# A change to a kernel

A Trainium2 kernel in raw Bass. Each change is traced through the code before it is run; then its result is given, and at the end why.

## The inputs

From the reference program:

~~~python
D_MODEL = 1024
BATCH = 1
SEQ = 512
DEPTH = 1
CHUNK = 64
N_MEM = 256
EPS = 1e-6
A_HEADS = 16
A_KV_HEADS = 2
A_HEAD_DIM = 64
A_GROUP = A_HEADS // A_KV_HEADS
WINDOW = 128
WIN_CHUNKS = WINDOW // CHUNK
KEY_SPAN = WIN_CHUNKS * CHUNK
REL_BUCKETS = 32
REL_MAX_DIST = WINDOW
X_HEADS = 4
X_HEAD_DIM = 128
POOL_WINDOWS = (2, 4, 8, 16)
POOL_GROUPS = len(POOL_WINDOWS)
POOL_GROUP_DIM = 128
POOL_WIDTH = POOL_GROUPS * POOL_GROUP_DIM
N_BRANCH = 3
D_FF = -(-8 * D_MODEL // 768) * 256
A_Q = A_HEADS * A_HEAD_DIM
A_KV = A_KV_HEADS * A_HEAD_DIM
X_Q = X_HEADS * X_HEAD_DIM
IN_COLS = A_Q + 2 * A_KV + X_Q + POOL_WIDTH + N_BRANCH * D_MODEL
kernel_name = "hybrid_swa_sink_pool_memxattn_block"
_drawn_inputs = setup_inputs
def setup_inputs(seed: int = 0) -> dict:
    key = jax.random.key(seed)
    ks = jax.random.split(key, 24)
    f32 = jnp.float32
    def nrm(k, shape, fan_in):
        return jax.random.normal(k, shape, f32) * (fan_in ** -0.5)
    def gain(k, shape):
        return jnp.ones(shape, f32) + 0.02 * jax.random.normal(k, shape, f32)
    L = DEPTH
    return {
        "x": jax.random.normal(ks[0], (BATCH, SEQ, D_MODEL), f32),
        "mem": jax.random.normal(ks[1], (BATCH, N_MEM, D_MODEL), f32),
        "norm_mix_pre": gain(ks[2], (L, D_MODEL)),
        "norm_mix_post": gain(ks[3], (L, D_MODEL)),
        "norm_mem": gain(ks[4], (L, D_MODEL)),
        "w_in": nrm(ks[5], (L, D_MODEL, IN_COLS), D_MODEL),
        "rel_bias": 0.1 * jax.random.normal(ks[6], (REL_BUCKETS, A_HEADS), f32),
        "attn_sinks": 0.5 * jax.random.normal(ks[7], (L, A_HEADS), f32),
        "w_mem_kv": nrm(ks[8], (L, D_MODEL, 2 * X_Q), D_MODEL),
        "w_pool_map": nrm(ks[9], (L, POOL_GROUPS, POOL_GROUP_DIM, POOL_GROUP_DIM), POOL_GROUP_DIM),
        "pool_scale": gain(ks[10], (L, POOL_WIDTH)),
        "w_branch_a": nrm(ks[11], (L, A_Q, D_MODEL), A_Q),
        "w_branch_x": nrm(ks[12], (L, X_Q, D_MODEL), X_Q),
        "w_branch_p": nrm(ks[13], (L, POOL_WIDTH, D_MODEL), POOL_WIDTH),
        "w_out": nrm(ks[14], (L, D_MODEL, D_MODEL), D_MODEL),
        "norm_ffn_pre": gain(ks[15], (L, D_MODEL)),
        "norm_ffn_post": gain(ks[16], (L, D_MODEL)),
        "w_ffn_gate": nrm(ks[17], (L, D_MODEL, D_FF), D_MODEL),
        "w_ffn_up": nrm(ks[18], (L, D_MODEL, D_FF), D_MODEL),
        "w_ffn_down": nrm(ks[19], (L, D_FF, D_MODEL), D_FF),
    }
def setup_inputs(seed=0):
    import zlib
    import numpy as np
    out = dict(_drawn_inputs(seed))
    spreads = {}
    factors = {'norm_mix_pre': 3.073,
     'norm_mix_post': 3.653,
     'norm_mem': 8.0,
     'rel_bias': 14.997,
     'attn_sinks': 64.0,
     'pool_scale': 9.841,
     'norm_ffn_pre': 3.447,
     'norm_ffn_post': 51.976}
    for name, (base, spread) in spreads.items():
        noise = np.random.default_rng([zlib.crc32(name.encode()), seed]).standard_normal(out[name].shape)
        drawn = base * np.exp(spread * noise) if base else spread * noise
        out[name] = __import__('jax').numpy.asarray(drawn.astype(out[name].dtype))
    for name, factor in factors.items():
        out[name] = (out[name] * factor).astype(out[name].dtype)
    return out
~~~

## The kernel

This version passes the check below. Parts that the changes do not touch are left out, as marked.

~~~python
import math
from contextlib import ExitStack
import numpy as np
import concourse.bass as bass
from concourse import mybir
F32 = mybir.dt.float32
F32R = mybir.dt.float32r
BF16 = mybir.dt.bfloat16
ALU = mybir.AluOpType
ACT = mybir.ActivationFunctionType
AX_X = mybir.AxisListType.X
P = 128
SEQ, D, N_MEM = 512, 1024, 256
TT, MT, KT = SEQ // P, N_MEM // P, D // P
CHUNK = 64
NC_ = SEQ // CHUNK
A_HEADS, HD, GROUPS = 16, 64, 2
KEYS = 2 * CHUNK
X_HEADS = 4
# ... lines 20 to 23 left out
EPS = 1e-6
# ... lines 25 to 30 left out
PIN_COL = QX_COL + X_HEADS * P
GATE_COL = PIN_COL + 4 * P
A_UNITS = GROUPS * NC_
X_UNITS = X_HEADS * 2
# ... lines 35 to 42 stand in the diff
    nb, n = REL_BUCKETS // 2, np.abs(rel)
    exact = nb // 2
    large = exact + (np.log(np.maximum(n, 1) / exact) / np.log(KEYS / exact) * (nb - exact)).astype(np.int32)
    ids = (rel > 0) * nb + np.where(n < exact, n, np.minimum(large, nb - 1))
# ... lines 47 to 53 stand in the diff
    steps += [[("pin", g)] for g in range(4)]
    def gates(jp):
        return [[("gate", 6 * jp + 2 * b + i)] for b in range(3) for i in range(2)]
    def merge(jp):
        a = [[("a", 2 * jp)], [("a", 2 * jp + 1)]]
# ... lines 59 to 64 stand in the diff
    n = len(steps)
    stream = [("step", s) for s in range(n)]
    for c, at in ((1, n - 2), (0, n - 6)):
        stream[at:at] = [("out", 2 * c), ("out", 2 * c + 1)]
    stream += [("out", k) for k in range(4, KT)]
# ... lines 70 to 76 stand in the diff
    NS = len(steps)
    tiles = [t for s in steps for t in s]
    tile_no = {t: n for n, t in enumerate(tiles)}
# ... lines 80 to 89 stand in the diff
    def row_bcast(v, n=D):
        return ap(v, 0, [[0, P], [1, n]])
    BASE = 16512
    def sb(name, kb, shape, dt=F32):
        return nc.alloc_sbuf_tensor_at(name, shape, dt, offset=BASE + int(kb * KB))
    raw = [sb(f"raw{i}", 8 * i, [P, 2, 1024]) for i in range(2)]
# ... lines 96 to 98 left out
    hT_hi, hT_lo = sb("hT_hi", 40, [P, KT, SEQ], F32R), sb("hT_lo", 56, [P, KT, SEQ], F32R)
    memT_hi, memT_lo = sb("memT_hi", 72, [P, KT, N_MEM], F32R), sb("memT_lo", 80, [P, KT, N_MEM], F32R)
    gates = sb("gates", 72, [P, 12, SEQ])
    k_dup = sb("k_dup", 96, [P, GROUPS, CHUNK + SEQ])
    v_c = sb("v_c", 100.5, [P, NC_, P])
    bias = sb("bias", 104.5, [P, GROUPS, 4, KEYS])
    mv = sb("mv", 108.5, [P, MT, X_HEADS, P])
    probs = [sb(f"probs{i}", 112.5 + 2 * i, [P, 4, P]) for i in range(2)]
    probsT = sb("probsT", 116.5, [P, 4, P])
    pooled = [sb(f"pooled{i}", 118.5 + 2.0625 * i, [P, PAD + SEQ]) for i in range(4)]
    vT = sb("vT", 118.5, [P, CHUNK + SEQ])
# ... lines 110 to 118 stand in the diff
    op_hi, op_lo = sb("op_hi", 176, [P, 4, SEQ], F32R), sb("op_lo", 184, [P, 4, SEQ], F32R)
    mvT = sb("mvT", 176, [P, X_HEADS, N_MEM])
# ... lines 121 to 124 left out
    mk = sb("mk", 200, [P, X_HEADS, N_MEM])
# ... lines 126 to 140 left out
    wd_hi = [sb(f"wd_hi{k}", a, [P, D], F32R) for k, a in enumerate(down_at)]
    wd_lo = [sb(f"wd_lo{k}", a + 4, [P, D], F32R) for k, a in enumerate(down_at)]
# ... lines 143 to 149 stand in the diff
        small_at[0] += 32 * math.ceil(4 * int(np.prod(shape[1:])) / 32) / KB
        return t
    sink = small("sink", [P, GROUPS, 4])
# ... lines 153 to 158 stand in the diff
    row_max = [small(f"row_max{i}", [P, 4]) for i in range(2)]
    neg_max = [small(f"neg_max{i}", [P, 4]) for i in range(2)]
    sink_gap = [small(f"sink_gap{i}", [P, 4]) for i in range(2)]
    row_sum = [small(f"row_sum{i}", [P, 4]) for i in range(2)]
    denom = [small(f"denom{i}", [P, 4]) for i in range(2)]
# ... lines 164 to 170 stand in the diff
        pair = [ctx.enter_context(nc.psum_tensor(f"pair{i}", [P, 2, SEQ], F32)) for i in range(4)]
        def bk(i):
            return pair[i // 2][:, i % 2, :]
        def row_bank(t, h):
            return bk(2 * PAIR_OF[t] + h)
        scores = pair[2]
# ... lines 177 to 183 stand in the diff
        rel_loaded, rel_built, rel_saved, bias_loaded = (sem(n) for n in ("rel_loaded", "rel_built", "rel_saved", "bias_loaded"))
        smalls_loaded = sem("smalls_loaded")
# ... lines 186 to 192 stand in the diff
        scores_full, scores_read, neg_max_ready, exps_done = (sem(n) for n in ("scores_full", "scores_read", "neg_max_ready", "exps_done"))
        probs_ready, probs_turned, probsT_ready = (sem(n) for n in ("probs_ready", "probs_turned", "probsT_ready"))
        o_full, o_hi_done, o_split = sem("o_full"), sem("o_hi_done"), sem("o_split")
        pool_diff_ready, map_hi_done = sem("pool_diff_ready"), sem("map_hi_done")
        sigmoid_ready, mixed_ready, mrg_hi_done, mrg_split = (sem(n) for n in ("sigmoid_ready", "mixed_ready", "mrg_hi_done", "mrg_split"))
        out_full, rows_gained, x1_ready = sem("out_full"), sem("rows_gained"), sem("x1_ready")
        ffn_full, silu_ready, prod_ready, f_hi_done, f_split = (sem(n) for n in ("ffn_full", "silu_ready", "prod_ready", "f_hi_done", "f_split"))
        down_used, down_full, result_ready, stored = (sem(n) for n in ("down_used", "down_full", "result_ready", "stored"))
# ... lines 201 to 205 left out
        def chunk_halves(first):
            kind, n = first
            if kind in ("out", "down"):
                w = w_out if kind == "out" else w_down
                return [w[P * (n + i):P * (n + i + 1), :] for i in range(2)]
            if kind == "ffn":
                v, col = (gate_v, up_v)[(n // 2) % 2], 2 * P * (n // 4)
            else:
                t, i = steps[n][0]
                if t == "p":
                    return [v[:, :, P * i:P * i + 2 * P] for v in (wp_v, wx_v)]
                if t == "mem":
                    v, col = w_mem_v, P * i
                elif t == "a":
                    v, col = wa_v, P * i
                elif t == "gate":
                    v, col = w_in_v, GATE_COL + D * (i % 6 // 2) + 2 * P * (i // 6)
                else:
                    v, col = w_in_v, {"k": K_COL, "q": 0, "qx": QX_COL, "pin": PIN_COL}[t] + P * i
            return [v[:, 4 * h:4 * h + 4, col:col + 2 * P] for h in range(2)]
        def raw_view(s):
            r = raw[s // 2 % 2]
            if stream[s][0] in ("out", "down"):
                return r[:, s % 2, :]
            return r[:, :, :].rearrange("p a (k c) -> p (a k) c", c=2 * P)[:, :, P * (s % 2):P * (s % 2) + P]
        def split_at(s):
            kind, n = stream[s]
            if kind == "step":
                return w_hi[n % 3][:, :, :], w_lo[n % 3][:, :, :]
            if kind == "ffn":
                return w_hi[n % 4][:, :, :], w_lo[n % 4][:, :, :]
            if kind == "out":
                return wo_hi[n][:, :], wo_lo[n][:, :]
            return wd_hi[n % ND][:, :], wd_lo[n % ND][:, :]
        def wait_split_free(eng, s):
            kind, n = stream[s]
            if kind == "step" and n >= 3:
                eng.wait_ge(tile_full, step_end[n - 3])
            elif kind == "out" and n < 4:
                eng.wait_ge(tile_full, tile_no[("gate", 23)] + 1)
            elif kind == "out":
                eng.wait_ge(tile_full, len(tiles))
                eng.wait_ge(mrg_split, KT)
            elif kind == "ffn" and n < 3:
                eng.wait_ge(tile_full, len(tiles))
            elif kind == "ffn" and n == 3:
                eng.wait_ge(out_full, TT)
            elif kind == "down" and n == 0:
                eng.wait_ge(rows_turned, E_V + 2 * TT)
            elif kind == "down" and n < 4:
                eng.wait_ge(ffn_full, 2 * FT - 4 + n)
            elif kind == "down" and n < ND:
# ... lines 258 to 266 stand in the diff
            eng.wait_ge(weights_hi, s + 1)
            hi, lo = split_at(s)
            eng.tensor_tensor(lo, raw_view(s), hi.bitcast(F32), ALU.subtract).then_inc(weights_split, 1)
# ... lines 270 to 275 left out
        def o_at(u, hi):
            kind, a, b = unit_of(u)
            if kind == "a":
                return (oa_hi if hi else oa_lo)[:, 4 * a:4 * a + 4, CHUNK * b:CHUNK * b + CHUNK]
            return (ox_hi if hi else ox_lo)[:, a, 2 * P * b:2 * P * b + 2 * P]
        def o_psum(u):
# ... lines 282 to 296 stand in the diff
            return t[:, bass.ds(n, 1), :].rearrange("p a b -> p (a b)")
        block = ctx.enter_context(nc.Block())
# ... lines 299 to 324 stand in the diff
            sp.dma_start(rel_dram, rel_row[:, :]).then_inc(rel_saved, 16)
            for i in range(4 * GROUPS):
                if i % 3 == 0:
                    load_chunk(6 + i // 3)
                if i == 0:
                    sp.wait_ge(rel_saved, 16)
# ... lines 331 to 338 left out
            sp.wait_ge(tile_full, len(tiles))
            for t in range(TT):
                sp.dma_start(x1[:, t, :], x[P * t:P * t + P, :]).then_inc(x_again[t], 16)
            sp.dma_start(g_post_b[:, :], row_bcast(g_mix_post)).then_inc(gain_loaded["post"], 16)
            sp.dma_start(g_ffn_pre_b[:, :], row_bcast(g_ffn_pre)).then_inc(gain_loaded["ffn_pre"], 16)
            for c in range(FFN0 // 2, FFN0 // 2 + 2):
                load_chunk(c)
            with sp.Fori(1, FT // 2) as f:
                for j, v in enumerate((gate_v, up_v)):
                    c = FFN0 // 2 + j
                    sp.wait_ge(weights_split, 2 * c - 2 + 4 * f)
                    for h in range(2):
                        sp.dma_start(raw[c % 2][:, h, :].rearrange("p (k n) -> p k n", k=4),
                                     v[:, 4 * h:4 * h + 4, bass.ds(2 * P * f, 2 * P)]).then_inc(raw_in[c % 2], 16)
            sp.wait_ge(x1_ready, TT)
            sp.dma_start(g_post_b[:, :], row_bcast(g_ffn_post)).then_inc(gain_loaded["ffn_post"], 16)
            for c in range(at_stream[("down", 0)] // 2, chunks):
                load_chunk(c)
            for t in range(TT):
                for h in range(2):
                    sp.wait_ge(result_ready, 2 * t + h + 1)
                    sp.dma_start(out[P * t:P * t + P, 512 * h:512 * h + 512], x1[:, t, 512 * h:512 * h + 512])\
                      .then_inc(stored, 16)
            sp.wait_ge(stored, 32 * TT)
# ... lines 363 to 369 stand in the diff
            pool.wait_ge(pool_chain, 1)
            pool.affine_select(out=ident[:, :], in_=ident[:, :], compare_op=ALU.not_equal, fill=1.0, base=0,
# ... lines 372 to 376 left out
            def link(ins):
                chain[0] += 1
                ins.then_inc(pool_chain, 1)
                pool.wait_ge(pool_chain, chain[0])
            def inverse_rms(n):
                c = norm_part[n]
                pool.wait_ge(squares_summed, c + 1)
                link(pool.tensor_scalar(meansq[:, n:n + 1], part_meansq[:, c:c + 1], 1.0, EPS, ALU.mult, ALU.add))
                if norm_parts[n] == 2:
                    pool.wait_ge(squares_summed, c + 2)
# ... lines 387 to 393 stand in the diff
                pool.memset(pooled[i][:, 0:PAD], 0.0).then_inc(pads_ready, 1)
            pool.wait_ge(pads_ready, 6)
            for g, w in enumerate(POOL_WINDOWS):
                src = pooled[g % 2]
                pool.wait_ge(tile_copied, copied_no[("pin", g)])
                if g >= 1:
                    pool.wait_ge(tile_full, tile_no[("map", g - 1)] + 1)
# ... lines 401 to 408 left out
                pool.tensor_tensor(diff[:, PAD:], diff[:, PAD:], src[:, PAD:], ALU.subtract).then_inc(pool_diff_ready, 1)
            for n in range(NORM_MIX, NORM_MIX + 3 * TT):
                inverse_rms(n)
        def diff_at(g):
# ... lines 413 to 418 stand in the diff
            act.activation(warm[:, :], minus_half[:, :], ACT.Square).then_inc(warmed, 1)
            def mean_square(src, n, scratch, h=0):
                c = norm_part[n] + h
                act.activation(scratch, src, ACT.Square, scale=1.0 / math.sqrt(D),
                               accum_out=part_meansq[:, c:c + 1]).then_inc(squares_summed, 1)
                act.wait_ge(squares_summed, c + 1)
            def turn_hi(e):
                act.wait_ge(rows_turned, e + 1)
                act.activation(turned_at(e, True), as4(bk(4 + e % 4)), ACT.Copy).then_inc(turned_hi, 1)
            def probsT_copy(u):
# ... lines 429 to 431 left out
                act.activation(probsT[:, :, :], as4(bk(6)), ACT.Copy).then_inc(probsT_ready, 1)
# ... lines 433 to 449 left out
            def o_hi(u):
                act.wait_ge(o_full, u + 1)
                act.activation(o_at(u, True), o_psum(u), ACT.Copy).then_inc(o_hi_done, 1)
            def take(t):
                kind, i = t
                n = tile_no[t]
# ... lines 456 to 463 stand in the diff
                        for half in range(2):
                            ins = act.activation(k_dup[64 * half:64 * half + 64, g, CHUNK:],
                                                 src[64 * g:64 * g + 64, :], ACT.Copy)
                    ins.then_inc(tile_copied, 1)
                elif kind == "v":
                    act.activation(vT[:, CHUNK:], src, ACT.Copy).then_inc(tile_copied, 1)
                elif kind == "q":
                    act.activation(q[:, i // 2, :, i % 2, :], src.rearrange("p (c t) -> p c t", c=NC_), ACT.Copy)\
                        .then_inc(tile_copied, 1)
                elif kind == "qx":
                    act.activation(qx[:, i, :], src, ACT.Copy).then_inc(tile_copied, 1)
                elif kind == "pin":
# ... lines 476 to 478 left out
                    act.activation(pooled[i % 2][:, PAD:], src, ACT.Copy).then_inc(tile_copied, 1)
                elif kind == "gate":
                    if i >= 12:
                        act.wait_ge(mrg_split, 2 * (i // 6) - 2)
                    act.activation(gates[:, i % 12, :], src, ACT.Copy).then_inc(tile_copied, 1)
                elif kind == "map":
                    act.activation(op_hi[:, i, :], src, ACT.Copy, scale=scale_p[:, i:i + 1]).then_inc(map_hi_done, 1)
            def sigmoids(j):
                for b in range(3):
                    i = 6 * (j // 2) + 2 * b + j % 2
                    act.wait_ge(tile_copied, copied_no[("gate", i)])
                    v = gates[:, i % 12, :]
                    act.activation(v, v, ACT.Sigmoid).then_inc(sigmoid_ready, 1)
            def merged_hi(j):
                act.wait_ge(mixed_ready, j + 1)
# ... lines 494 to 507 stand in the diff
            done = 2
            for s in range(NS):
# ... lines 510 to 520 left out
                    probsT_copy(u - 1)
                if s >= 1:
# ... lines 523 to 531 stand in the diff
                    exps(u)
                if steps[s][0][0] == "a":
                    sigmoids(steps[s][0][1])
# ... lines 535 to 590 left out
        def _(dve):
            chain = [0]
            def link(ins):
                chain[0] += 1
                ins.then_inc(vec_chain, 1)
                dve.wait_ge(vec_chain, chain[0])
            def norm_rows(dst, src, n, gain):
                dve.wait_ge(rstd_ready, n + 1)
                dve.scalar_tensor_tensor(out=dst, in0=src, scalar=rstd[:, n:n + 1], in1=gain, op0=ALU.mult,
                                         op1=ALU.mult).then_inc(rows_normed, 1)
            def turn_lo(e):
                dve.wait_ge(turned_hi, e + 1)
                dve.tensor_tensor(turned_at(e, False), as4(bk(4 + e % 4)), turned_at(e, True).bitcast(F32),
# ... lines 604 to 610 stand in the diff
                dve.wait_ge(scores_full, u + 1)
                if kind == "a":
# ... lines 613 to 620 left out
                    dve.scalar_tensor_tensor(out=pr[:, :, :].rearrange("p (a b) k -> p a b k", a=2),
# ... lines 622 to 624 left out
                                             op0=ALU.mult, op1=ALU.add).then_inc(scores_read, 1)
# ... lines 626 to 653 left out
            def map_lo(g):
                dve.wait_ge(map_hi_done, g + 1)
                dve.scalar_tensor_tensor(out=op_lo[:, g, :], in0=bk(tile_no[("map", g)] % 4), scalar=scale_p[:, g:g + 1],
                                         in1=op_hi[:, g, :].bitcast(F32), op0=ALU.mult, op1=ALU.subtract)\
                   .then_inc(tile_merged, 1)
            def merge(t):
# ... lines 660 to 663 left out
                dve.wait_ge(tile_full, n + 1)
# ... lines 665 to 667 left out
                dst = mixed[j % 2] if kind == "a" else part
                dve.tensor_tensor(dst[:, :], bk(n % 4), gate, ALU.mult).then_inc(tile_merged, 1)
                dve.wait_ge(tile_merged, merged_no[t])
                if kind != "a":
                    ins = dve.tensor_tensor(mixed[j % 2][:, :], mixed[j % 2][:, :], part[:, :], ALU.add)
# ... lines 673 to 676 left out
            def merged_lo(j):
                dve.wait_ge(mrg_hi_done, j + 1)
# ... lines 679 to 698 stand in the diff
            for s in range(NS):
# ... lines 700 to 706 left out
                if s - 1 == X_AFTER[-1]:
                    turned_x(TT - 1)
# ... lines 709 to 722 stand in the diff
                    dve.wait_ge(rel_loaded, 16)
                    ranges = bucket_ranges()
                    for n, (a, b, bucket) in enumerate(ranges):
# ... lines 726 to 729 left out
                if s == 11:
# ... lines 731 to 740 stand in the diff
                merge(t)
            for j in (KT - 2, KT - 1):
                merged_lo(j)
            def gained(t, h, n, number):
                dve.wait_ge(squares_summed, norm_part[n] + h + 1)
                dve.tensor_tensor(y[t % 2][:, 512 * h:512 * h + 512], row_bank(t, h),
                                  g_post_b[:, 512 * h:512 * h + 512], ALU.mult).then_inc(rows_gained, 1)
# ... lines 748 to 751 left out
            def h2_lo(t):
                for h in range(2):
                    dve.wait_ge(turned_hi, E_X + 2 * t + h + 1)
                    dst = (slice(None), slice(4 * h, 4 * h + 4), slice(P * t, P * t + P))
                    dve.tensor_tensor(h2T_lo[dst], as4(row_bank(t, h)), h2T_hi[dst].bitcast(F32), ALU.subtract)\
                       .then_inc(turned_split, 1)
# ... lines 758 to 808 left out
            for t in range(TT):
# ... lines 810 to 813 left out
                dve.wait_ge(rstd_ready, NORM_POST + t + 1)
                for h in range(2):
                    add_rows(t, NORM_POST + t, 512 * h, 512 * h + 512).then_inc(result_ready, 1)
        @block.tensor
        def _(pe):
# ... lines 819 to 825 left out
            def turn_to(dst, src):
                for i in range(4):
                    ins = pe.transpose(dst[:, P * i:P * i + P], src[:, P * i:P * i + P], ident[:, :])
# ... lines 829 to 835 stand in the diff
                kind, i = t
                n = tile_no[t]
                dst = bk(n % 4)
                if n >= 4:
                    before = tiles[n - 4]
                    if before in copied_no:
                        pe.wait_ge(tile_copied, copied_no[before])
                    else:
                        pe.wait_ge(tile_merged, merged_no[before])
                if kind == "map":
# ... lines 846 to 851 stand in the diff
                if s == 0:
                    pe.wait_ge(half_split, 1)
                else:
                    pe.wait_ge(weights_split, at_stream[("step", s)] + 1)
                if kind == "mem":
                    xhi, xlo, dst = memT_hi, memT_lo, dst[:, 0:N_MEM]
                elif kind in ("a", "p", "x"):
# ... lines 859 to 866 stand in the diff
                    pe.wait_ge(o_split, A_UNITS)
                if kind == "p":
                    pe.wait_ge(tile_merged, merged_no[("map", 3)])
                if kind == "x":
                    pe.wait_ge(o_split, UNITS)
# ... lines 872 to 880 stand in the diff
                        midway()
                ins.then_inc(tile_full, 1)
            def unit_scores(u):
# ... lines 884 to 886 left out
                else:
                    pe.wait_ge(turned_split, E_V)
                if kind == "a":
                    pe.wait_ge(tile_copied, copied_no[("q", 4 * a + 3)])
# ... lines 891 to 895 left out
                else:
                    pe.wait_ge(tile_copied, copied_no[("qx", a)])
# ... lines 898 to 901 left out
            def unit_turn(u):
# ... lines 903 to 905 left out
                for i in range(4):
                    dst = i if u < A_UNITS else 2 * (i % 2) + i // 2
                    ins = pe.transpose(bk(6)[:, P * dst:P * dst + P], probs[u % 2][:, i, :], ident[:, :])
                ins.then_inc(probs_turned, 1)
            def unit_out(u):
# ... lines 911 to 918 left out
                else:
                    for m in range(MT):
                        ins = pe.matmul(bk(7)[:, 0:2 * P], mv[:, m, a, :], probsT[:, 2 * m:2 * m + 2, :],
                                        start=(m == 0), stop=(m == MT - 1))
                ins.then_inc(o_full, 1)
            def warm_up(n, bank):
# ... lines 925 to 940 stand in the diff
                    unit_scores(u)
                midway = (lambda: unit_turn(u - 1)) if 0 <= u - 1 < UNITS else None
                for t in steps[s]:
# ... lines 944 to 946 left out
                    unit_out(u - 1)
# ... lines 948 to 954 stand in the diff
                        e = E_X + m
                        pe.wait_ge(turned_split, e - 3)
                        for h in range(X_HEADS):
                            ins = pe.transpose(bk(4 + e % 4)[:, P * h:P * h + P], mvT[:, h, P * m:P * m + P], ident[:, :])
                        ins.then_inc(rows_turned, 1)
                    for half in range(2):
                        e = E_MV + half
                        pe.wait_ge(turned_split, e - 3)
                        for i in range(4):
                            c = 4 * half + i
# ... lines 965 to 971 stand in the diff
                if t == 1:
                    pe.wait_ge(tile_merged, merged_no[tiles[-1]])
                for k in range(KT):
                    if t == 0:
                        pe.wait_ge(weights_split, at_stream[("out", k)] + 1)
# ... lines 977 to 1020 left out
            for t in range(TT):
                for h in range(2):
                    for k in range(FT - TAIL, FT):
                        if t == 0 and h == 0:
                            pe.wait_ge(weights_split, at_stream[("down", k)] + 1)
# ... lines 1026 to 1031 left out
def kernel(**inputs):
# ... lines 1033 to 1036 left out
    for name in _INS:
        a = np.ascontiguousarray(inputs[name])
        if name != "rel_bias":
            a = a[0]
        if name == "rel_bias":
# ... lines 1042 to 1047 stand in the diff
        arrays[f"in_{name}"] = a
        args.append(nc.dram_tensor(f"in_{name}", a.shape, mybir.dt.from_np(a.dtype), kind="ExternalInput").ap())
    result = nc.dram_tensor("result", (SEQ, D), F32, kind="ExternalOutput").ap()
# ... lines 1051 to 1053 left out
~~~

## The check

Each version is built for the chip and then run in the instruction-level simulator with its race detector on. The run must end, and the outputs must be finite and agree with the reference within bounds. A version can fail by a data race, a semaphore race, a deadlock, NaN or inf, wrong values, a read of memory that it has not written, or a refusal by the build. The simulator fills memory that was never written with NaN and refuses most reads of bytes that still belong to an earlier tile. The race detector takes semaphore waits and drains, with what follows from them, as order. Queue order serves between TensorE's matmuls and transposes, except in the row-tile case below; on another engine it does not order a compute instruction's write after an earlier compute instruction's read, whatever the distance. It also counts as data races, when nothing orders them, two engines on one PSUM bank and 32-partition quadrant, reads included; two matmuls from different row tiles of one tiling mode into one bank and quadrant; and two Pool instructions in which different Q7 cores both read or both write the same 16 partitions, the cores being counted from each operand's start partition. A wait on an engine's compute instruction covers its earlier compute instructions. Most reads of SBUF or PSUM bytes last written under another tensor's name are refused, padding included.

## Change 1, to the kernel above

~~~diff
--- before.py
+++ after.py
@@ -35,8 +35,9 @@
 UNITS = A_UNITS + X_UNITS
 KB = 1024
 PAIR_OF = (2, 0, 1, 3)
-WARM_UP = (30, 0, 3)
-X_AFTER = (2, 3, 5, 6)
+WARM_UP = (12, 28)
+X_AT = 2
+X_AFTER = (3, 4, 5, 6)
 TAIL = 8
 def bucket_ranges():
     rel = np.arange(-(KEYS - 1), CHUNK)[::-1]
@@ -47,7 +48,7 @@
     cuts = [0] + [i for i in range(1, len(ids)) if ids[i] != ids[i - 1]] + [len(ids)]
     return [(a, b, int(ids[a])) for a, b in zip(cuts, cuts[1:])]
 def plan():
-    steps = [[("mem", h)] for h in range(2 * X_HEADS)]
+    steps = [[("mem", h)] for h in (4, 5, 6, 7, 0, 1, 2, 3)]
     steps += [[("k", 0)], [("v", 0)]]
     steps += [[("q", j)] for j in range(8)]
     steps += [[("qx", h)] for h in range(X_HEADS)]
@@ -59,6 +60,8 @@
         return a + [[("p", j), ("x", j)] for j in (2 * jp, 2 * jp + 1)]
     steps += gates(0) + gates(1)
     steps += merge(0) + gates(2) + merge(1) + gates(3) + merge(2) + merge(3)
+    steps[2].append(("mem_sum", 0))
+    steps[4].append(("mem_scale", 0))
     first = steps.index([("pin", 0)])
     for g in range(4):
         steps[first + 3 + 2 * g].append(("map", g))
@@ -70,7 +73,7 @@
     stream += [("ffn", e) for e in range(2 * FT)]
     stream += [("down", k) for k in range(FT)]
     return steps, stream
-def encoder_block(nc, x, mem, g_mix_pre, g_mix_post, g_mem, w_in, rel_bias, sinks, w_mem_kv, w_pool_map,
+def encoder_block(nc, x, mem_t, g_mix_pre, g_mix_post, g_mem, w_in, rel_bias, sinks, w_mem_kv, w_pool_map,
                   pool_scale, w_branch_a, w_branch_x, w_branch_p, w_out, g_ffn_pre, g_ffn_post,
                   w_gate, w_up, w_down, out):
     steps, stream = plan()
@@ -80,10 +83,14 @@
     step_end = np.cumsum([len(s) for s in steps]).tolist()
     at_stream = {g: n for n, g in enumerate(stream)}
     UNIT0 = steps.index([("q", 5)])
+    step_of = {t: n for n, s in enumerate(steps) for t in s}
+    def evict_order(t):
+        return step_of[t], t[0] != "mem_scale"
     copied_kinds = ("mem", "k", "v", "q", "qx", "pin", "gate")
     copied_no, merged_no = {}, {}
-    for t in tiles:
-        d = copied_no if t[0] in copied_kinds else merged_no
+    for t in sorted(tiles, key=evict_order):
+        by_act = t[0] in copied_kinds and not (t[0] == "mem" and t[1] < X_HEADS)
+        d = copied_no if by_act else merged_no
         d[t] = len(d) + 1
     def ap(t, offset, pattern):
         return bass.AP(t.tensor, t.offset + offset, pattern)
@@ -110,9 +117,11 @@
     mrg_hi, mrg_lo = sb("mrg_hi", 96, [P, KT, SEQ], F32R), sb("mrg_lo", 112, [P, KT, SEQ], F32R)
     oa_hi, oa_lo = sb("oa_hi", 128, [P, 8, SEQ], F32R), sb("oa_lo", 144, [P, 8, SEQ], F32R)
     x_in = sb("x_in", 128, [P, TT, D])
-    mem_in = sb("mem_in", 144, [P, MT, D])
+    memT_in = sb("memT_in", 144, [P, KT, N_MEM])
     square0 = sb("square0", 152, [P, D])
-    g_mem_b = sb("g_mem_b", 156, [P, D])
+    mem_sq = sb("mem_sq", 160, [P, KT, N_MEM])
+    diag = sb("diag", 168, [P, MT, P])
+    mem_scale = sb("mem_scale", 169, [P, N_MEM])
     q = sb("q", 160, [P, 4, NC_, 2, CHUNK])
     g_mix_pre_b = sb("g_mix_pre_b", 172, [P, D])
     ox_hi, ox_lo = sb("ox_hi", 160, [P, 4, SEQ], F32R), sb("ox_lo", 168, [P, 4, SEQ], F32R)
@@ -143,7 +152,7 @@
     w_map = sb("w_map", 204, [P, 4, P])
     square1 = sb("square1", 204, [P, D], BF16)
     ident = sb("ident", 206, [P, P])
-    gain_row, ones_row = sb("gain_row", 188, [1, D]), sb("ones_row", 196, [1, P])
+    gain_row, ones = sb("gain_row", 188, [1, D]), sb("ones", 196, [P, P])
     small_at = [206.5]
     def small(name, shape):
         t = sb(name, small_at[0], shape)
@@ -153,6 +162,7 @@
     scale_p = small("scale_p", [P, 4])
     inv_count = small("inv_count", [P, PAD])
     minus_half, warm = small("minus_half", [P, 1]), small("warm", [P, 1])
+    inv_d, g_mem_c = small("inv_d", [P, 1]), small("g_mem_c", [P, KT])
     part_meansq = small("part_meansq", [P, 26])
     meansq = small("meansq", [P, 20])
     rstd = small("rstd", [P, 20])
@@ -164,7 +174,7 @@
     inv_denom = [small(f"inv_denom{i}", [P, 4]) for i in range(2)]
     assert small_at[0] <= 207.8
     rel_dram = nc.dram_tensor("rel_scratch", [A_HEADS, 192], F32, kind="Internal").ap()
-    NORM_MEM, NORM_X, NORM_MIX, NORM_POST = 0, MT, MT + TT, MT + 3 * TT
+    NORM_X, NORM_MIX, NORM_POST, NORM_MEM = 0, TT, 3 * TT, 4 * TT
     norm_parts = [1] * NORM_MIX + [2, 1] * TT + [2] * TT
     norm_part = [sum(norm_parts[:n]) for n in range(len(norm_parts))]
     with ExitStack() as ctx:
@@ -177,7 +187,7 @@
         def sem(name):
             return ctx.enter_context(nc.semaphore(name))
         raw_in = [sem(f"raw_in{i}") for i in range(2)]
-        mem_loaded = [sem(f"mem_loaded{i}") for i in range(MT)]
+        mem_loaded = [sem(f"mem_loaded{i}") for i in range(2)]
         x_loaded = [sem(f"x_loaded{i}") for i in range(TT)]
         x_again = [sem(f"x_again{i}") for i in range(TT)]
         gain_loaded = {n: sem(f"gain_{n}") for n in ("mem", "pre", "post", "ffn_pre", "ffn_post")}
@@ -186,7 +196,10 @@
         consts_ready, pads_ready, warmed = sem("consts_ready"), sem("pads_ready"), sem("warmed")
         ones_ready, gain_spread, gain_copied = sem("ones_ready"), sem("gain_spread"), sem("gain_copied")
         pool_chain, vec_chain = sem("pool_chain"), sem("vec_chain")
-        weights_hi, weights_split, half_split = sem("weights_hi"), sem("weights_split"), sem("half_split")
+        weights_hi, weights_split = sem("weights_hi"), sem("weights_split")
+        half_in, half_hi, half_split = sem("half_in"), sem("half_hi"), sem("half_split")
+        mem_hi_done, mem_split = sem("mem_hi_done"), sem("mem_split")
+        mem_summed, mem_rstd_ready, diag_ready = (sem(n) for n in ("mem_summed", "mem_rstd_ready", "diag_ready"))
         squares_summed, rstd_ready = sem("squares_summed"), sem("rstd_ready")
         rows_normed, rows_turned, turned_hi, turned_split = (sem(n) for n in ("rows_normed", "rows_turned", "turned_hi", "turned_split"))
         tile_full, tile_copied, tile_merged = sem("tile_full"), sem("tile_copied"), sem("tile_merged")
@@ -258,9 +271,11 @@
                 eng.wait_ge(ffn_full, 2 * FT)
             elif kind == "down":
                 eng.wait_ge(down_used, n - ND + 1)
+        def raw_count(c):
+            return 32 * (c // 2 + 1) - (16 if c % 2 == 0 else 0)
         def split_hi(eng, s):
             if s % 2 == 0:
-                eng.wait_ge(raw_in[s // 2 % 2], 32 * (s // 4 + 1))
+                eng.wait_ge(raw_in[s // 2 % 2], raw_count(s // 2))
             wait_split_free(eng, s)
             eng.activation(split_at(s)[0], raw_view(s), ACT.Copy).then_inc(weights_hi, 1)
         def split_lo(eng, s):
@@ -282,15 +297,14 @@
             v = bk(7)[:, 0:2 * P]
             return v.rearrange("p (j q) -> p j q", j=4) if u < A_UNITS else v
         def turned_at(e, hi):
-            t, h = (e // 2, e % 2) if e < 2 * MT else (e // 2 - MT, e % 2)
-            dst = ((memT_hi, memT_lo) if e < 2 * MT else (hT_hi, hT_lo))[0 if hi else 1]
-            return dst[:, 4 * h:4 * h + 4, P * t:P * t + P]
+            t, h = e // 2, e % 2
+            return (hT_hi if hi else hT_lo)[:, 4 * h:4 * h + 4, P * t:P * t + P]
         def as4(v):
             return v.rearrange("p (j q) -> p j q", j=4)
-        E_MEM, E_X = 2 * MT, 2 * MT + 2 * TT
+        E_X = 2 * TT
         E_MV, E_V = E_X + 2, E_X + 4
         FFN0 = at_stream[("ffn", 0)]
-        RAW_FFN = [32 * ((FFN0 + 4 + 2 * h) // 4 + 1) for h in range(2)]
+        RAW_FFN = [raw_count((FFN0 + 4 + 2 * h) // 2) for h in range(2)]
         def ffn_raw(i):
             return raw_view(FFN0 + i)
         def f_tile(t, n):
@@ -299,26 +313,32 @@
         @block.sync
         def _(sp):
             chunks = len(stream) // 2
+            def load_half(c, h, signal):
+                src, dst = chunk_halves(stream[2 * c])[h], raw[c % 2][:, h, :]
+                if len(src.shape) == 3:
+                    dst = dst.rearrange("p (k n) -> p k n", k=4)
+                sp.dma_start(dst, src).then_inc(signal, 16)
             def load_chunk(c):
                 if c >= 2:
                     sp.wait_ge(weights_split, 2 * c - 2)
-                for h, src in enumerate(chunk_halves(stream[2 * c])):
-                    dst = raw[c % 2][:, h, :]
-                    if len(src.shape) == 3:
-                        dst = dst.rearrange("p (k n) -> p k n", k=4)
-                    sp.dma_start(dst, src).then_inc(raw_in[c % 2], 16)
-            for m in range(MT):
-                sp.dma_start(mem_in[:, m, :], mem[P * m:P * m + P, :]).then_inc(mem_loaded[m], 16)
-            sp.dma_start(g_mem_b[:, :], row_bcast(g_mem)).then_inc(gain_loaded["mem"], 16)
-            load_chunk(0)
+                for h in range(2):
+                    load_half(c, h, raw_in[c % 2])
+            def load_x(t):
+                sp.dma_start(x_in[:, t, :], x[P * t:P * t + P, :]).then_inc(x_loaded[t], 16)
+            for h, signal in enumerate((half_in, raw_in[0])):
+                sp.dma_start(memT_in[:, 4 * h:4 * h + 4, :], mem_t[:, 4 * h:4 * h + 4, :]).then_inc(mem_loaded[h], 16)
+                load_half(0, h, signal)
             load_chunk(1)
-            for t in range(TT):
-                sp.dma_start(x_in[:, t, :], x[P * t:P * t + P, :]).then_inc(x_loaded[t], 16)
+            load_x(0)
+            load_x(1)
+            load_chunk(2)
+            load_x(2)
+            load_x(3)
             for half in range(2):
                 sp.dma_start(sink[64 * half:64 * half + 64, :, :], ap(sinks, 8 * half, [[0, 64], [4, 2], [1, 4]]))\
                   .then_inc(smalls_loaded, 16)
             sp.dma_start(scale_p[:, :], pool_scale).then_inc(smalls_loaded, 16)
-            for c in range(2, 6):
+            for c in range(3, 6):
                 load_chunk(c)
             sp.dma_start(w_map[:, :, :], w_pool_map.rearrange("g c d -> c g d")).then_inc(smalls_loaded, 16)
             sp.wait_ge(rel_built, 1)
@@ -363,7 +383,8 @@
         @block.gpsimd
         def _(pool):
             pool.memset(ident[:, :], 0.0).then_inc(pool_chain, 1)
-            pool.memset(ones_row[:, :], 1.0).then_inc(ones_ready, 1)
+            pool.memset(ones[:, :], 1.0).then_inc(ones_ready, 1)
+            pool.memset(inv_d[:, :], 1.0 / D).then_inc(ones_ready, 1)
             pool.memset(minus_half[:, :], -0.5).then_inc(consts_ready, 1)
             for i in range(PAD):
                 pool.memset(inv_count[:, i:i + 1], 1.0 / (i + 1)).then_inc(consts_ready, 1)
@@ -387,7 +408,25 @@
                     link(pool.tensor_tensor(meansq[:, n:n + 1], meansq[:, n:n + 1], part_meansq[:, c + 1:c + 2], ALU.add))
                 pool.tensor_tensor(rstd[:, n:n + 1], meansq[:, n:n + 1], minus_half[:, :], ALU.pow)\
                     .then_inc(rstd_ready, 1)
-            for n in range(MT + TT):
+            def mem_sum_of_squares():
+                for h in range(2):
+                    pool.wait_ge(mem_loaded[h], 16)
+                    v = memT_in[:, 4 * h:4 * h + 4, :]
+                    link(pool.tensor_tensor(mem_sq[:, 4 * h:4 * h + 4, :], v, v, ALU.mult))
+                for n in (4, 2, 1):
+                    ins = pool.tensor_tensor(mem_sq[:, 0:n, :], mem_sq[:, 0:n, :], mem_sq[:, n:2 * n, :], ALU.add)
+                    if n > 1:
+                        link(ins)
+                    else:
+                        ins.then_inc(mem_summed, 1)
+            mem_sum_of_squares()
+            for n in range(TT):
+                if n == 2:
+                    pool.wait_ge(tile_merged, merged_no[("mem_sum", 0)])
+                    for m in range(MT):
+                        c = NORM_MEM + m
+                        pool.tensor_tensor(rstd[:, c:c + 1], meansq[:, c:c + 1], minus_half[:, :], ALU.pow)\
+                            .then_inc(mem_rstd_ready, 1)
                 inverse_rms(n)
             pool.wait_ge(rows_turned, E_V)
             for i in range(4):
@@ -413,6 +452,7 @@
             return pooled[2 + (g + 1) % 2]
         @block.scalar
         def _(act):
+            act.dma_start(g_mem_c[:, :], g_mem).then_inc(gain_loaded["mem"], 16)
             act.dma_start(gain_row[:, :], ap(g_mix_pre, 0, [[D, 1], [1, D]])).then_inc(gain_loaded["pre"], 16)
             act.dma_start(relT[:, :], rel_bias).then_inc(rel_loaded, 16)
             act.wait_ge(consts_ready, 1)
@@ -456,8 +496,7 @@
                 src = bk(n % 4)
                 act.wait_ge(tile_full, n + 1)
                 if kind == "mem":
-                    dst = mk[:, i, :] if i < X_HEADS else mvT[:, i - X_HEADS, :]
-                    act.activation(dst, src[:, 0:N_MEM], ACT.Copy).then_inc(tile_copied, 1)
+                    act.activation(mvT[:, i - X_HEADS, :], src[:, 0:N_MEM], ACT.Copy).then_inc(tile_copied, 1)
                 elif kind == "k":
                     act.wait_ge(pads_ready, 2)
                     for g in range(GROUPS):
@@ -494,14 +533,17 @@
                 act.activation(mrg_hi[:, j, :], mixed[j % 2][:, :], ACT.Copy).then_inc(mrg_hi_done, 1)
             def turned_x(t):
                 for h in range(2):
-                    turn_hi(E_MEM + 2 * t + h)
-            for m in range(MT):
-                act.wait_ge(mem_loaded[m], 16)
-                mean_square(mem_in[:, m, :], NORM_MEM + m, square0[:, :])
-            for m in range(MT):
-                for h in range(2):
-                    turn_hi(2 * m + h)
-                split_hi(act, m)
+                    turn_hi(2 * t + h)
+            act.wait_ge(gain_loaded["mem"], 16)
+            for h, (loaded, n, done_hi) in enumerate(((half_in, 16, half_hi), (raw_in[0], 16, weights_hi))):
+                act.wait_ge(mem_loaded[h], 16)
+                for k in range(4 * h, 4 * h + 4):
+                    act.activation(memT_hi[:, k, :], memT_in[:, k, :], ACT.Copy, scale=g_mem_c[:, k:k + 1])\
+                       .then_inc(mem_hi_done, 1)
+                act.wait_ge(loaded, n)
+                ks = slice(4 * h, 4 * h + 4)
+                act.activation(split_at(0)[0][:, ks, :], raw_view(0)[:, ks, :], ACT.Copy).then_inc(done_hi, 1)
+            split_hi(act, 1)
             act.wait_ge(gain_spread, 2)
             act.activation(g_mix_pre_b[:, :], pair[1][:, :, :].rearrange("p a b -> p (a b)"), ACT.Copy)\
                .then_inc(gain_copied, 1)
@@ -523,9 +565,10 @@
                     for t in steps[s - 1]:
                         if t in copied_no or t[0] == "map":
                             take(t)
-                if s < TT:
-                    act.wait_ge(x_loaded[s], 16)
-                    mean_square(x_in[:, s, :], NORM_X + s, square0[:, :])
+                if X_AT <= s < X_AT + TT:
+                    t = s - X_AT
+                    act.wait_ge(x_loaded[t], 16)
+                    mean_square(x_in[:, t, :], NORM_X + t, square0[:, :])
                 if s - 1 in X_AFTER[:-1]:
                     turned_x(X_AFTER.index(s - 1))
                 if 0 <= u < UNITS:
@@ -604,7 +647,7 @@
                                   ALU.subtract).then_inc(turned_split, 1)
             def turned_x(t):
                 for h in range(2):
-                    turn_lo(E_MEM + 2 * t + h)
+                    turn_lo(2 * t + h)
             def maxima(u):
                 kind, a, b = unit_of(u)
                 pr, mx = probs[u % 2], row_max[u % 2]
@@ -679,20 +722,37 @@
                 dve.tensor_tensor(mrg_lo[:, j, :], mixed[j % 2][:, :], mrg_hi[:, j, :].bitcast(F32), ALU.subtract)\
                    .then_inc(mrg_split, 1)
                 dve.wait_ge(mrg_split, j + 1)
+            def mem_evicted(t):
+                kind, i = t
+                n = tile_no[t]
+                src = bk(n % 4)
+                dve.wait_ge(tile_full, n + 1)
+                if kind == "mem_sum":
+                    c = NORM_MEM
+                    dve.tensor_scalar(meansq[:, c:c + MT], src[:, 0:MT], 1.0, EPS, ALU.mult, ALU.add)\
+                       .then_inc(tile_merged, 1)
+                elif kind == "mem_scale":
+                    dve.tensor_copy(mem_scale[:, :], src[:, 0:N_MEM]).then_inc(tile_merged, 1)
+                    dve.wait_ge(tile_merged, merged_no[t])
+                else:
+                    dve.tensor_tensor(mk[:, i, :], src[:, 0:N_MEM], mem_scale[:, :], ALU.mult).then_inc(tile_merged, 1)
+            def mem_diagonal():
+                for m in range(MT):
+                    dve.wait_ge(mem_rstd_ready, m + 1)
+                    dve.tensor_scalar(diag[:, m, :], ident[:, :], rstd[:, NORM_MEM + m:NORM_MEM + m + 1], None, ALU.mult)\
+                       .then_inc(diag_ready, 1)
             dve.wait_ge(gain_loaded["mem"], 16)
-            for m in range(MT):
-                norm_rows(mem_in[:, m, :], mem_in[:, m, :], NORM_MEM + m, g_mem_b[:, :])
-            turn_lo(0)
-            turn_lo(1)
-            dve.wait_ge(weights_hi, 1)
             hi, lo = split_at(0)
-            for h, signal in enumerate((half_split, weights_split)):
-                if h == 1:
-                    turn_lo(2)
+            for h, (hi_done, signal) in enumerate(((half_hi, half_split), (weights_hi, weights_split))):
+                for k in range(4 * h, 4 * h + 4):
+                    dve.wait_ge(mem_hi_done, k + 1)
+                    dve.scalar_tensor_tensor(out=memT_lo[:, k, :], in0=memT_in[:, k, :], scalar=g_mem_c[:, k:k + 1],
+                                             in1=memT_hi[:, k, :].bitcast(F32), op0=ALU.mult, op1=ALU.subtract)\
+                       .then_inc(mem_split, 1)
+                dve.wait_ge(hi_done, 1)
                 ks = slice(4 * h, 4 * h + 4)
                 dve.tensor_tensor(lo[:, ks, :], raw_view(0)[:, ks, :], hi[:, ks, :].bitcast(F32), ALU.subtract)\
                    .then_inc(signal, 1)
-            turn_lo(3)
             split_lo(dve, 1)
             dve.wait_ge(gain_copied, 1)
             done = 2
@@ -709,14 +769,19 @@
                 while done < stream_upto(s):
                     split_lo(dve, done)
                     done += 1
-                if s < TT:
-                    norm_rows(x_in[:, s, :], x_in[:, s, :], NORM_X + s, g_mix_pre_b[:, :])
+                if X_AT <= s < X_AT + TT:
+                    t = s - X_AT
+                    norm_rows(x_in[:, t, :], x_in[:, t, :], NORM_X + t, g_mix_pre_b[:, :])
                 if s >= 1:
-                    for t in steps[s - 1]:
+                    for t in sorted(steps[s - 1], key=evict_order):
                         if t[0] == "map":
                             map_lo(t[1])
                         elif t[0] in "axp":
                             merge(t)
+                        elif t in merged_no:
+                            mem_evicted(t)
+                if s == 4:
+                    mem_diagonal()
                 if s - 1 in X_AFTER[:-1]:
                     turned_x(X_AFTER.index(s - 1))
                 if s == X_AFTER[-1] + 1:
@@ -731,10 +796,12 @@
                     for e in range(E_X, E_V):
                         dve.wait_ge(rows_turned, e + 1)
                         if e < E_MV:
-                            dst = mv[:, e - E_X, :, :]
+                            c = NORM_MEM + e - E_X
+                            ins = dve.tensor_scalar(mv[:, e - E_X, :, :], as4(bk(4 + e % 4)), rstd[:, c:c + 1], None,
+                                                    ALU.mult)
                         else:
-                            dst = v_c[:, 4 * (e - E_MV):4 * (e - E_MV) + 4, :]
-                        dve.tensor_copy(dst, as4(bk(4 + e % 4))).then_inc(turned_split, 1)
+                            ins = dve.tensor_copy(v_c[:, 4 * (e - E_MV):4 * (e - E_MV) + 4, :], as4(bk(4 + e % 4)))
+                        ins.then_inc(turned_split, 1)
                 if 0 <= u < UNITS:
                     normalise(u)
             for t in steps[NS - 1]:
@@ -829,7 +896,7 @@
                 ins.then_inc(rows_turned, 1)
             def turn_rows(src, e):
                 pe.wait_ge(rows_normed, e // 2 + 1)
-                if E_MEM <= e:
+                if e >= 4:
                     pe.wait_ge(turned_split, e - 3)
                 turn_to(bk(4 + e % 4), src)
             def tile(t, s, midway=None):
@@ -846,6 +913,18 @@
                     pe.wait_ge(pool_diff_ready, i + 1)
                     pe.matmul(dst, w_map[:, i, :], diff_at(i)[:, PAD:], start=True, stop=True).then_inc(tile_full, 1)
                     return
+                if kind == "mem_sum":
+                    pe.wait_ge(mem_summed, 1)
+                    for m in range(MT):
+                        ins = pe.matmul(dst[:, m:m + 1], mem_sq[:, 0, P * m:P * m + P], inv_d[:, :], start=True, stop=True)
+                    ins.then_inc(tile_full, 1)
+                    return
+                if kind == "mem_scale":
+                    pe.wait_ge(diag_ready, MT)
+                    for m in range(MT):
+                        ins = pe.matmul(dst[:, P * m:P * m + P], ones[:, :], diag[:, m, :], start=True, stop=True)
+                    ins.then_inc(tile_full, 1)
+                    return
                 whi, wlo = w_hi[s % 3], w_lo[s % 3]
                 if s == 2:
                     pe.wait_ge(gain_copied, 1)
@@ -859,8 +938,6 @@
                     xhi, xlo = {"a": (oa_hi, oa_lo), "p": (op_hi, op_lo), "x": (ox_hi, ox_lo)}[kind]
                 else:
                     xhi, xlo = hT_hi, hT_lo
-                if s == 0:
-                    pe.wait_ge(turned_split, E_MEM - 1)
                 if kind == "k":
                     pe.wait_ge(turned_split, E_X)
                 if kind == "a":
@@ -872,9 +949,10 @@
                 ks = {"p": range(4), "x": range(4, 8)}.get(kind, range(8))
                 for k in ks:
                     kx = k - 4 if kind == "x" else k
+                    if s == 0:
+                        pe.wait_ge(mem_split, k + 1)
                     if s == 0 and k == 4:
                         pe.wait_ge(weights_split, 1)
-                        pe.wait_ge(turned_split, E_MEM)
                     ins = three(dst, whi[:, k, :], wlo[:, k, :], xhi[:, kx, :], xlo[:, kx, :],
                                 k == ks[0], k == ks[-1])
                     if midway and k == ks[len(ks) // 2 - 1]:
@@ -925,16 +1003,13 @@
                 for _ in range(n):
                     pe.transpose(bk(bank)[:, 0:P], ident[:, :], ident[:, :])
             pe.wait_ge(consts_ready, PAD + 2)
-            for m in range(MT):
-                warm_up(WARM_UP[m], 7)
-                for h in range(2):
-                    turn_rows(mem_in[:, m, 512 * h:512 * h + 512], 2 * m + h)
-            pe.wait_ge(ones_ready, 1)
+            warm_up(WARM_UP[0], 7)
+            pe.wait_ge(ones_ready, 2)
             pe.wait_ge(gain_loaded["pre"], 16)
             for h in range(2):
-                pe.matmul(bk(2 + h), ones_row[:, :], gain_row[:, 512 * h:512 * h + 512], start=True, stop=True)\
+                pe.matmul(bk(2 + h), ones[0:1, :], gain_row[:, 512 * h:512 * h + 512], start=True, stop=True)\
                   .then_inc(gain_spread, 1)
-                warm_up(WARM_UP[MT], 1)
+            warm_up(WARM_UP[1], 7)
             for s in range(NS):
                 u = s - UNIT0
                 if 0 <= u < UNITS:
@@ -948,7 +1023,7 @@
                 if s in X_AFTER:
                     t = X_AFTER.index(s)
                     for h in range(2):
-                        turn_rows(x_in[:, t, 512 * h:512 * h + 512], E_MEM + 2 * t + h)
+                        turn_rows(x_in[:, t, 512 * h:512 * h + 512], 2 * t + h)
                 if s == 10:
                     pe.wait_ge(tile_copied, copied_no[("v", 0)])
                     for m in range(MT):
@@ -965,7 +1040,7 @@
                             ins = pe.transpose(bk(4 + e % 4)[:, P * i:P * i + P], vT[:, CHUNK * c:CHUNK * c + P], ident[:, :])
                         ins.then_inc(rows_turned, 1)
             def turn_h2(t):
-                pe.wait_ge(rows_normed, MT + TT + t + 1)
+                pe.wait_ge(rows_normed, TT + t + 1)
                 for h in range(2):
                     turn_to(row_bank(t, h), y[t % 2][:, 512 * h:512 * h + 512])
             for t in range(TT):
@@ -1042,6 +1117,10 @@
             a = a.T
         elif name == "pool_scale":
             a = a.reshape(4, P).T
+        elif name == "mem":
+            a = a.T.reshape(KT, P, N_MEM).transpose(1, 0, 2)
+        elif name == "norm_mem":
+            a = a.reshape(KT, P).T
         elif name == "attn_sinks":
             a = a.reshape(GROUPS, 2, 2, 2).transpose(2, 0, 3, 1)
         a = np.ascontiguousarray(a)
~~~

### Trace

1. The hunks, in order.
- Constants: `WARM_UP`, `X_AT = 2`, `X_AFTER = (3, 4, 5, 6)`.
- `plan()`: mem order 4-7 then 0-3; `mem_sum` joins step 2 and `mem_scale` step 4.
- Numbering: `evict_order`; mem 0-3 move to `merged_no`.
- SBUF: `memT_in` 144, `mem_sq` 160, `diag` 168, `mem_scale` 169, `ones` [P,P] at 196; smalls `inv_d`, `g_mem_c`.
- NORM indices: mem last.
- Semaphores: half, mem and diag ones added.
- `raw_count`, `turned_at`, `E_X = 2 * TT`, `RAW_FFN`.
- SP: half loads and x order.
- Pool: sum of squares and mem rstd.
- ACT: `g_mem_c` DMA, scaled `memT_hi`, x from s = 2.
- DVE: `memT_lo`, `mem_evicted`, `mem_diagonal`, scaled mv.
- PE: two new tile kinds, `mem_split` waits, warm-ups in bank 7.
- Host: mem and norm_mem rearranged.

2. Is the algebra still the same? The gain is applied per d, in `scale=g_mem_c[:, k:k + 1]`, and rstd per memory row n commutes with the projection. `mem_sq` is summed over k = 8, then matmul with `inv_d` sums the partitions: out[n] = mean square, EPS added on DVE. `ones`^T times diag gives rstd[n] on every partition, so mk[:, i, n] is scaled by column. mv has n on its partitions and takes `rstd[:, c:c + 1]`. The host view `a.T.reshape(KT, P, N_MEM).transpose(1, 0, 2)` puts d = 128k + p at [p, k], the layout the removed transposes produced, and `a.reshape(KT, P).T` matches it. The lo part is in0 * g - hi. Values agree.

3. Numbering. Tiles: mem4 0, mem5 1, mem6 2, mem_sum 3, mem7 4, mem0 5, mem_scale 6, mem1 7, mem2 8, mem3 9, k 10, v 11, q0 12, q1 13. Is DVE's order the order of `merged_no`? `evict_order` gives False first to mem_scale, so mem_sum 1, mem_scale 2, mem0 3, mem1 4, mem2 5, mem3 6; the loop runs `sorted(steps[s - 1], key=evict_order)`, the same key. `t[0] in "axp"` is a substring test; "mem_sum" and "mem" fail it and reach `elif t in merged_no`. ACT's copied numbers are mem4..7 = 1..4, k = 5, in its own order. Counts agree.

4. Does mem_scale close a cycle? PE step 2 needs `mem_summed`; Pool reaches it with only the mem DMAs. DVE at s = 2 norms x0, needing ACT's square at s = 2 and Pool n = 0. At s = 3 it norms x1 (Pool n = 1) before evicting mem_sum; Pool blocks on mem_sum only at n = 2. Then `mem_rstd_ready` reaches 2 and n = 2 proceeds. DVE at s = 4 norms x2, evicts mem7, then `mem_diagonal`; PE's mem_scale in step 4 gets `diag_ready` 2.

Splitting step n needs `step_end[n - 3]`; step 7 needs 7 tiles, mem_scale included. `stream_upto` is left out; PE needs step s + 2 split while step s runs at most, and splitting two ahead at s = 4 asks step_end[3] = 5, met by mem7. No cycle shows.

5. x turns. PE after step 3: rows_normed 1 from s = 2. After step 5: e = 4 asks turned_split 1, from DVE's `turned_x(0)` at s = 4 after the diagonal. After step 6: e = 7 asks 4, from s = 5. The last, `turned_x(TT - 1)`, is at s = 7, before k's wait `turned_split, E_X` = 8 in step 8. At s = 10, e = 8 asks 5 and e = 11 asks 8. `turn_h2` waits TT + t + 1, with the mem norms gone from rows_normed. `h2_lo` counts from E_X = 8 turned_hi, exactly the eight x turns. Consistent.

6. Weight halves. `half_in` takes chunk 0's first half, raw_in[0] 16 for the second. Chunk 2 then brings raw_in[0] to 48 = 32*2-16; chunk 1 has raw_in[1] 32; chunk 3, 64. Could chunk 2's DMA feed the wait for 16? `load_chunk(2)` waits weights_split 2, which DVE gives after `weights_hi` 2, itself after ACT's wait. That also orders ACT's and DVE's raw[0] reads before the overwrite. SP blocked there holds back only x2 and x3, wanted at s = 4. PE's k loop: half_split 1, mem_split k + 1, weights_split 1 at k = 4; DVE issues them in that order.

7. Memory reuse. q spans 160-176 over `mem_sq` (160-168), `diag` (168-169), `mem_scale` (169-170) and `g_mix_pre_b`. ACT's q0 write covers 160-164 after q0's tile_full, later on PE than mem_sum's matmul; Pool's adds precede `mem_summed`. mem_scale bytes lie in q4/q5, tiles 16 and 17; q1 made PE wait tile 9 (mem3) merged, DVE's last read of mem_scale. `oa_lo` over `memT_in` comes units later, behind mem_split and mem_summed. Closed by `pe.wait_ge(tile_merged, merged_no[before])`.

`ones` grows only in partitions; its free bytes are the old ones, and the last read is PE's mem_scale, whose tile_full DVE waits at s = 5. mvT at 176 is now written from s = 1; the tensors of lines 121-124 are left out, so a neighbour there cannot be judged.

Smalls in bytes: sink 32, scale_p 32, inv_count 64, minus_half and warm 64, the new pair 64, part_meansq 128, meansq 96, rstd 96, twelve of 32 = 384; total 960, ending at 207.44 below 207.8. rstd columns reach 17 of 20.

8. mk is now written by DVE, and left-out lines in `unit_scores` may wait only ACT counts. Is mk read too early? PE has already waited on mem3 merged in tile q1, and x units come behind unit 0's wait `turned_split, E_V`.

9. Pool and constants. Each `mem_sq` step is linked, the last signalled; all operands start at partition 0, so each core keeps its own 16 partitions. DVE reads `ident` after `mem_rstd_ready`, a later Pool instruction than the select. PE waits `ones_ready, 2`, covering `inv_d`. ACT and DVE both wait gain "mem" 16.

10. PSUM. Gain rows sit in banks 2 and 3; PE's `s == 2` wait on gain_copied is reached in mem6 before mem_sum writes bank 3. Two `start=True` matmuls share a bank in disjoint columns; the Trainium skill's PSUM page says only bits are cleared, and nothing accumulates afterwards. Warm-ups in bank 7 precede e = 3 on the same engine. The mk product has one PSUM input. Operands legal.

11. No fault stands. The riskiest new access is `mem_scale` in q's bytes, closed by PE's wait on mem3 before q1. Residual doubt rests on left-out lines (an old `E_MEM` use, a neighbour of mvT, `stream_upto`). The forecast is a pass.

Verdict before the run: it passes the check (chance of passing: 86 in 100).

### Result

The version passed the check. It also gave the right result on a Trainium2 chip.

## Why change 1 passed

A near version deadlocked:

~~~text
DeadlockException: Deadlock detected!
simulate(): machine quiescent with 20 timeline(s) still parked — deadlock:
  core 0 I-1546: parked on SemWait { wait: SyncWait { sync_type: semaphore, id: 148, ant_name: Some("tile_merged"), wait_mode: sem_ge_imm, wait_value: Some(3), wait_reg: None }, receive_overhead_ns: 11 }
  core 0 I-205: parked on SemWait { wait: SyncWait { sync_type: semaphore, id: 118, ant_name: Some("rel_built"), wait_mode: sem_ge_imm, wait_value: Some(1), wait_reg: None }, receive_overhead_ns: 0 }
[cut]
~~~

From that version to this one:

~~~diff
--- before.py
+++ after.py
@@ -84,7 +84,10 @@
     at_stream = {g: n for n, g in enumerate(stream)}
     UNIT0 = steps.index([("q", 5)])
+    step_of = {t: n for n, s in enumerate(steps) for t in s}
+    def evict_order(t):
+        return step_of[t], t[0] != "mem_scale"
     copied_kinds = ("mem", "k", "v", "q", "qx", "pin", "gate")
     copied_no, merged_no = {}, {}
-    for t in tiles:
+    for t in sorted(tiles, key=evict_order):
         by_act = t[0] in copied_kinds and not (t[0] == "mem" and t[1] < X_HEADS)
         d = copied_no if by_act else merged_no
@@ -771,5 +774,5 @@
                     norm_rows(x_in[:, t, :], x_in[:, t, :], NORM_X + t, g_mix_pre_b[:, :])
                 if s >= 1:
-                    for t in sorted(steps[s - 1], key=lambda t: t[0] != "mem_scale"):
+                    for t in sorted(steps[s - 1], key=evict_order):
                         if t[0] == "map":
                             map_lo(t[1])
~~~

The place where the change could most easily have broken is the DVE's wait on its own count. `mem_evicted` evicts `mem_scale` with `dve.tensor_copy(mem_scale[:, :], ...)` and then runs `dve.wait_ge(tile_merged, merged_no[t])`. That step is `[("mem", 0), ("mem_scale", 0)]`: PE fills mem0 first, but DVE must evict `mem_scale` first, because mem0's product reads it.

The numbering has to follow DVE's order. `for t in sorted(tiles, key=evict_order)`, with `return step_of[t], t[0] != "mem_scale"`, gives mem_sum 1, mem_scale 2, mem0 3. The copy raises `tile_merged` to 2 and the wait asks for 2.

The near version numbered with `for t in tiles`: mem_sum 1, mem0 2, mem_scale 3. DVE still evicted `mem_scale` first, so the count stood at 2 while the wait asked for 3. The next increment was mem0's, behind that wait on the same engine. I-1546, parked on `tile_merged` with `wait_value: Some(3)`, fits this exactly. The `rel_built` wait is likely downstream, since DVE builds that table later.

The rule comes from the code: a count used as a completion number must be assigned in the order of the increments.

The trace in hindsight. The forecast was right. Step 3 decided it: it set mem_sum 1, mem_scale 2, mem0 3 against the key of DVE's loop and found them equal, though it did not quote the wait inside `mem_evicted` that would have hung.

Step 4 is false in one detail: "DVE at s = 4 norms x2, evicts mem7". mem7 is in `copied_no`, so ACT copies it; at s = 4 DVE evicts nothing. The no-cycle conclusion stands.

Step 6 has two false details. SP blocked at `load_chunk(2)` holds back more than x2 and x3: the sink and `scale_p` loads and every later SP transfer stand behind it, and x3 is wanted at s = 5. DVE also does not issue the signals in PE's order: it raises `mem_split` to 4 before `half_split`, and to 8 before the first `weights_split`. Neither does harm, since DVE reaches all these counts, `weights_split` 2 included, before its step loop and without waiting on PE.

Step 4 rested on the unprinted `stream_upto`, and step 7 left mvT's neighbours among unprinted lines open. The pass settles these doubts, and the one about an old `E_MEM` use, for the simulator; the chip run also gave the right result.

To carry over. When a change makes an engine evict two tiles of one step in a different order from the one in which they are produced, check that the completion numbers follow the eviction order, above all where that engine waits on its own increment.
